# A change to a kernel

A Trainium2 kernel in Tile. Each change is traced through the code before it is run; then its result is given, and at the end why.

## The inputs

From the reference program:

~~~python
D_MODEL = 1024
BATCH = 1
SEQ = 1024
DEPTH = 1
GRID_W = 64
CTX_LEN = 256
N_MIXERS = 4
EPS = 1e-6
N_MOD = 6
FNET_GROUPS = 4
FNET_GROUP_DIM = D_MODEL // FNET_GROUPS
NA_HEADS = 16
NA_HEAD_DIM = D_MODEL // NA_HEADS
NA_WIN_ROWS = 8
NA_WIN_COLS = 16
SG_CHUNK = 128
SG_GROUPS = 4
SG_DIM = D_MODEL
SG_GROUP_DIM = SG_DIM // SG_GROUPS
ATT_HEADS = 16
ATT_KV_HEADS = 4
ATT_GROUP = ATT_HEADS // ATT_KV_HEADS
ATT_HEAD_DIM = D_MODEL // ATT_HEADS
ATT_Q_BLOCK = 128
ROPE_THETA = 10000.0
FFN_DIM = 2816
FFN_CONV = 3
kernel_name = "hybrid_interleaved_diffusion_trunk"
_drawn_inputs = setup_inputs
def setup_inputs(seed: int = 0) -> dict:
    key = jax.random.key(seed)
    ks = iter(jax.random.split(key, 32))
    D = D_MODEL
    inv = D ** -0.5
    n_a, n_b, n_c, n_d = (_layers_using(m) for m in range(N_MIXERS))
    qkv_dim = (ATT_HEADS + 2 * ATT_KV_HEADS) * ATT_HEAD_DIM
    return {
        "x": _normal(next(ks), (BATCH, SEQ, D), 1.0),
        "c": _normal(next(ks), (BATCH, D), 1.0),
        "ctx": _normal(next(ks), (BATCH, CTX_LEN, D), 1.0),
        "c_ctx": _normal(next(ks), (D,), 1.0),
        "w_mod": _normal(next(ks), (DEPTH, D, N_MOD * D), 0.5 * inv),
        "b_mod": _normal(next(ks), (DEPTH, N_MOD * D), 0.01),
        "g_norm_mix": 1.0 + _normal(next(ks), (DEPTH, D), 0.02),
        "g_norm_ffn": 1.0 + _normal(next(ks), (DEPTH, D), 0.02),
        "w_ffn_up": _normal(next(ks), (DEPTH, D, 2 * FFN_DIM), inv),
        "w_ffn_conv": _normal(next(ks), (DEPTH, FFN_CONV, FFN_DIM), FFN_CONV ** -0.5),
        "b_ffn_conv": _normal(next(ks), (DEPTH, FFN_DIM), 0.01),
        "w_ffn_down": _normal(next(ks), (DEPTH, FFN_DIM, D), FFN_DIM ** -0.5),
        "w_fnet_out": _normal(next(ks), (n_a, D, D), inv),
        "w_na_qkv": _normal(next(ks), (n_b, D, 3 * D), inv),
        "na_rel_bias": _normal(next(ks), (n_b, NA_HEADS, 2 * NA_WIN_ROWS - 1, 2 * NA_WIN_COLS - 1), 0.1),
        "w_na_out": _normal(next(ks), (n_b, D, D), inv),
        "w_sg_in": _normal(next(ks), (n_c, D, 2 * SG_DIM), inv),
        "g_sg_v": 1.0 + _normal(next(ks), (n_c, SG_DIM), 0.02),
        "w_sg_spatial": _normal(next(ks), (n_c, SG_GROUPS, SG_CHUNK, SG_CHUNK), SG_CHUNK ** -0.5),
        "b_sg_spatial": 1.0 + _normal(next(ks), (n_c, SG_GROUPS, SG_CHUNK), 0.01),
        "w_sg_out": _normal(next(ks), (n_c, SG_DIM, D), SG_DIM ** -0.5),
        "w_att_qkv": _normal(next(ks), (n_d, D, qkv_dim), inv),
        "g_att_q": 1.0 + _normal(next(ks), (n_d, ATT_HEAD_DIM), 0.02),
        "g_att_k": 1.0 + _normal(next(ks), (n_d, ATT_HEAD_DIM), 0.02),
        "w_att_out": _normal(next(ks), (n_d, ATT_HEADS * ATT_HEAD_DIM, D), (ATT_HEADS * ATT_HEAD_DIM) ** -0.5),
        "g_final": 1.0 + _normal(next(ks), (D,), 0.02),
    }
def setup_inputs(seed=0):
    import zlib
    import numpy as np
    out = dict(_drawn_inputs(seed))
    spreads = {}
    factors = {'b_mod': 5.031, 'g_norm_mix': 8.0, 'g_norm_ffn': 8.0, 'b_ffn_conv': 47.9, 'g_final': 8.168}
    for name, (base, spread) in spreads.items():
        noise = np.random.default_rng([zlib.crc32(name.encode()), seed]).standard_normal(out[name].shape)
        drawn = base * np.exp(spread * noise) if base else spread * noise
        out[name] = jnp.asarray(drawn.astype(out[name].dtype))
    for name, factor in factors.items():
        out[name] = (out[name] * factor).astype(out[name].dtype)
    return out
~~~

## The kernel

This version passes the check below.

~~~python
from contextlib import ExitStack
import numpy as np
import concourse.bass as bass
import concourse.tile as tile
from concourse import mybir
from concourse._compat import with_exitstack
F32 = mybir.dt.float32
F32R = mybir.dt.float32r
AF = mybir.ActivationFunctionType
ALU = mybir.AluOpType
PSUM = bass.MemoryType.PSUM
D = 1024
L = 1024
KT = 8
NCH = 22
EPS = 1e-6
V_BMOD, V_GMIX, V_GFFN, V_GFIN, V_W0, V_W1, V_W2, V_BC, V_C, V_SEL = 0, 48, 56, 64, 72, 94, 116, 138, 160, 168
NV = 171
K_CS, K_SL, K_ID = 0, 512, 544
NK = 672
@with_exitstack
def fourier_ffn_kernel(ctx: ExitStack, tc: tile.TileContext, xf, xs, xt, cb, wmod, vecs, cst, ml, sp, wfa, wfb, wfl, wup,
                       wdn, out):
    nc = tc.nc
    P = 128
    const = ctx.enter_context(tc.tile_pool(name="const", bufs=1, reuse_waits="tile"))
    psum = ctx.enter_context(tc.tile_pool(name="psum", bufs=1, reuse_waits="tile", space=PSUM))
    def bank(name):
        return psum.tile([P, 512], F32, tag="b", bufs=6, name=name)
    def small(name):
        return psum.tile([P, 512], F32, tag="m", bufs=2, name=name)
    vec = const.tile([P, NV], F32, name="vec")
    mods = const.tile([P, 6, KT], F32, name="mods")
    G1 = const.tile([P, KT], F32, name="G1")
    G2 = const.tile([P, KT], F32, name="G2")
    ngt1 = const.tile([P, KT], F32, name="ngt1")
    ones = const.tile([P, P], F32, name="ones")
    nc.vector.memset(ones, 1.0)
    mhalf = const.tile([P, 16], F32, name="mhalf")
    nc.vector.memset(mhalf, -0.5)
    ident = const.tile([P, P], F32, name="ident")
    wu0 = ctx.enter_context(tc.tile_pool(name="wu0", bufs=1, reuse_waits="tile"))
    wm = ctx.enter_context(tc.tile_pool(name="wm", bufs=1, reuse_waits="tile", side="right"))
    pq_pool = tc.tile_pool(name="pq", bufs=1, reuse_waits="tile", side="right")
    pq = pq_pool.__enter__()
    xp_pool = tc.tile_pool(name="xp", bufs=1, reuse_waits="tile", side="right")
    xp = xp_pool.__enter__()
    ck_pool = tc.tile_pool(name="ck", bufs=1, reuse_waits="tile")
    ck = ck_pool.__enter__().tile([P, K_ID], F32, name="ck")
    st_pool = tc.tile_pool(name="stage", bufs=1, reuse_waits="tile")
    st = st_pool.__enter__()
    xst = st.tile([36, D], F32, name="xst")
    spt = st.tile([36, D], F32, name="spt")
    junk0 = st.tile([P, D], F32, name="junk0")
    xraw = [None] * 8
    for k in (1, 3, 5, 7, 0, 2, 4, 6):
        xraw[k] = st.tile([P, D], F32, name=f"xr{k // 4}{k % 4}")
    nc.sync.dma_start(out=xst, in_=xs)
    crow = st.tile([1, D], F32, name="crow")
    nc.sync.dma_start(out=crow, in_=cb)
    cps = [small(f"c{x}") for x in range(2)]
    for x in range(2):
        nc.tensor.matmul(cps[x], lhsT=ones[0:1, :], rhs=crow[:, 512 * x:512 * x + 512], start=True, stop=True)
    for k in range(8):
        nc.sync.dma_start(out=xraw[k], in_=xf[k])
    nc.sync.dma_start(out=spt, in_=sp)
    mls = [xp.tile([P, 512], F32, name=f"mls{i}") for i in range(3)]
    for i in range(3):
        nc.sync.dma_start(out=mls[i], in_=ml[i])
    nc.sync.dma_start(out=vec, in_=vecs)
    nc.sync.dma_start(out=ident, in_=cst[:, K_ID:K_ID + P])
    silc = const.tile([P, D], F32, name="silc")
    sil32 = xp.tile([P, KT, 32], F32, name="sil32")
    nc.gpsimd.memset(sil32, 0.0)
    def stage(name):
        return wm.tile([P, D], F32, tag="wm", bufs=3, name=name)
    loads = [0]
    def wm_load(s, n, late=False):
        if late or loads[0] % 7 < 3:
            t = stage(f"wm{s}{n}")
        else:
            t = wu0.tile([P, D], F32, tag="wu", bufs=4, name=f"wm{s}{n}")
        loads[0] += 1
        nc.sync.dma_start(out=t, in_=wmod[s, n])
        return t
    def mod_bias(s, src):
        nc.vector.tensor_tensor(out=mods[:, s, :], in0=src, in1=vec[:, V_BMOD + 8 * s:V_BMOD + 8 * s + 8], op=ALU.add)
    def mod_tiles(s, lo, hi, late=False):
        for n in range(lo, hi):
            t = wm_load(s, n, late)
            nc.vector.tensor_tensor_reduce(out=t, in0=t, in1=silc, scale=1.0, scalar=0.0, op0=ALU.mult, op1=ALU.add,
                                           accum_out=mods[:, s, n:n + 1])
    def mod_section(s, late=False):
        mod_tiles(s, 0, KT, late)
        mod_bias(s, mods[:, s, :])
    def mod_section_pe(s):
        rows = [small(f"gr{s}{x}") for x in range(2)]
        for q in range(2):
            tiles = []
            for j in range(4):
                if (q, j) == (1, 3):
                    nc.sync.dma_start(out=ck, in_=cst[:, :K_ID])
                tiles.append(wm_load(s, 4 * q + j))
            for x in range(2):
                for j in range(4):
                    nc.tensor.matmul(rows[x][32 * j:32 * j + 32, :], lhsT=sil32[:, 4 * q + j, :],
                                     rhs=tiles[j][:, 512 * x:512 * x + 512], start=(q == 0), stop=(q == 1))
        row = xp.tile([P, D], F32, name=f"row{s}")
        for x in range(2):
            nc.scalar.copy(out=row[:, 512 * x:512 * x + 512], in_=rows[x])
        ps = small(f"gps{s}")
        for n in range(KT):
            nc.tensor.matmul(ps[:, n:n + 1], lhsT=row[:, n * P:(n + 1) * P], rhs=vec[:, V_SEL:V_SEL + 1],
                             start=True, stop=True)
        return ps
    ss = const.tile([P, 9], F32, name="ss")
    rr = const.tile([P, 9], F32, name="rr")
    def rstd_cols(lo, hi, power):
        nc.vector.tensor_scalar(out=rr[:, lo:hi], in0=ss[:, lo:hi], scalar1=1.0 / D, scalar2=EPS,
                                op0=ALU.mult, op1=ALU.add)
        nc.gpsimd.tensor_tensor(out=rr[:, lo:hi], in0=rr[:, lo:hi], in1=power, op=ALU.pow)
    se, de, so, do = (xp.tile([P, D], F32, name=n) for n in ("se", "de", "so", "do"))
    oe, oo = ([xp.tile([P, D], F32, name=f"{n}{i}") for i in range(2)] for n in ("oe", "oo"))
    nc.vector.memset(ss, 1.0)
    def square_sum(i, f):
        src, acc = xraw[4 * i + f], ss[:, 4 * i + f:4 * i + f + 1]
        if f in ((1, 3), (0, 1))[i]:
            junk = st.tile([P, D], F32, tag="z2", bufs=1, name=f"junk{i}{f}")
            nc.vector.tensor_tensor_reduce(out=junk, in0=src, in1=src, scale=1.0, scalar=0.0, op0=ALU.mult,
                                           op1=ALU.add, accum_out=acc)
        else:
            nc.scalar.activation(out=junk0, in_=src, func=AF.Square, accum_out=acc)
    xsr = xp.tile([36, D], F32R, name="xsr")
    spr = xp.tile([36, D], F32R, name="spr")
    halves = (slice(0, 512), slice(512, D))
    ws = {}
    def scaled(i, cs_):
        for f in (0, 2):
            x = xraw[4 * i + f]
            nc.scalar.activation(out=x[:, cs_], in_=x[:, cs_], func=AF.Copy, scale=rr[:, 4 * i + f:4 * i + f + 1])
    def pairs(i, cs_, name, op):
        for n, f in ((name, 0), (name + "2", 2)):
            t = ws[i, n] = st.tile([P, D], F32, tag=n, bufs=1 + (name == "w"), name=f"{n}{i}{cs_.start}")[:, cs_]
            nc.vector.scalar_tensor_tensor(out=t, in0=xraw[4 * i + f + 1][:, cs_],
                                           scalar=rr[:, 4 * i + f + 1:4 * i + f + 2], in1=xraw[4 * i + f][:, cs_],
                                           op0=ALU.mult, op1=op)
    def fold(eng, out, x, y, cs_, op):
        eng.tensor_tensor(out=out[:, cs_], in0=x, in1=y, op=op)
    def odd(i, cs_):
        w, w2 = ws[i, "w"], ws[i, "w2"]
        fold(nc.gpsimd, oe[i], w2, w, cs_, ALU.subtract)
        fold(nc.gpsimd, oo[i], w, w2, cs_, ALU.add)
    def even(i, cs_):
        z, z2 = ws[i, "z"], ws[i, "z2"]
        fold(nc.vector, xraw[4 * i], z, z2, cs_, ALU.add)
        fold(nc.vector, xraw[4 * i + 2], z, z2, cs_, ALU.subtract)
    def both(eng, cs_, f, s_, d_):
        x, y = xraw[f][:, cs_], xraw[4 + f][:, cs_]
        fold(eng, s_, x, y, cs_, ALU.add)
        fold(eng, d_, x, y, cs_, ALU.subtract)
    manual = ExitStack()
    manual.enter_context(tc.manual_schedule(engines={nc.vector.engine}))
    with tc.manual_schedule(engines={nc.gpsimd.engine, nc.scalar.engine}):
        nc.scalar.activation(out=junk0[:36], in_=xst, func=AF.Square, accum_out=ss[:36, 8:9])
        rstd_cols(8, 9, mhalf[:, :1])
        nc.scalar.activation(out=xsr, in_=xst, func=AF.Copy, scale=rr[:36, 8:9])
        nc.vector.scalar_tensor_tensor(out=xsr[32:36], in0=xst[32:36], scalar=rr[32:36, 8:9],
                                       in1=xsr[32:36].bitcast(F32), op0=ALU.mult, op1=ALU.subtract)
        for f in range(4):
            square_sum(0, f)
        rstd_cols(0, 4, mhalf[:, :4])
        full = slice(0, D)
        scaled(0, full)
        for f in range(4):
            square_sum(1, f)
        nc.scalar.copy(out=spr, in_=spt)
        nc.scalar.activation(out=sil32[:, :, 0], in_=vec[:, V_C:V_C + KT], func=AF.Silu)
        pairs(0, full, "w", ALU.subtract)
        fold(nc.gpsimd, oe[0], ws[0, "w2"], ws[0, "w"], full, ALU.subtract)
        rstd_cols(4, 8, mhalf[:, :4])
        fold(nc.gpsimd, oo[0], ws[0, "w"], ws[0, "w2"], full, ALU.add)
        pairs(0, full, "z", ALU.add)
        even(0, full)
        for x, cs_ in enumerate(halves):
            scaled(1, cs_)
            pairs(1, cs_, "w", ALU.subtract)
            odd(1, cs_)
            pairs(1, cs_, "z", ALU.add)
            even(1, cs_)
            both(nc.vector, cs_, 0, se, de)
            both(nc.vector if x else nc.gpsimd, cs_, 2, so, do)
        for x in range(2):
            nc.scalar.activation(out=silc[:, 512 * x:512 * x + 512], in_=cps[x], func=AF.Silu)
    st_pool.__exit__(None, None, None)
    gps1 = mod_section_pe(1)
    ac_pool = tc.tile_pool(name="ac", bufs=1, reuse_waits="tile")
    acp = ac_pool.__enter__()
    ac = [acp.tile([P, 1026], F32, name=f"ac{dt}") for dt in range(KT)]
    dgl = acp.tile([P, KT, 32], F32, name="dgl")
    pst = {}
    def step1_odd(dt, i):
        ds_ = slice(dt * P, (dt + 1) * P)
        if i == 0:
            pst[dt] = bank(f"po{dt}")
            nc.tensor.matmul(pst[dt], lhsT=xsr[:, ds_], rhs=spr[:, 512:], start=True, stop=False)
        for t, c0 in ((oe[i], 0), (oo[i], 256)):
            nc.tensor.matmul(pst[dt][:, c0:c0 + 256], lhsT=t[:, ds_], rhs=mls[i][:, c0:c0 + 256], start=False,
                             stop=(i == 1 and c0 > 0))
        if i == 1:
            nc.scalar.copy(out=ac[dt][:, 2:].rearrange("p (a b) -> p a b", b=512)[:, :, 256:],
                           in_=pst[dt].rearrange("p (a b) -> p a b", b=256))
    def step1_even(dt):
        ds_ = slice(dt * P, (dt + 1) * P)
        ps = bank(f"pe{dt}")
        nc.tensor.matmul(ps, lhsT=xsr[:, ds_], rhs=spr[:, :512], start=True, stop=False)
        for t, o, n, c0 in ((se, 0, 129, 0), (de, 1, 128, 129), (so, 257, 128, 257), (do, 258, 127, 385)):
            nc.tensor.matmul(ps[:, o:o + 2 * n - 1:2], lhsT=t[:, ds_], rhs=mls[2][:, c0:c0 + n], start=False,
                             stop=(t is do))
        nc.gpsimd.memset(ac[dt][:, 257:258], 0.0)
        nc.gpsimd.memset(ac[dt][:, 514:515], 0.0)
        nc.scalar.copy(out=ac[dt][:, 0:257], in_=ps[:, :257])
        nc.scalar.copy(out=ac[dt][:, 515:770], in_=ps[:, 257:])
    for dt in range(3):
        step1_odd(dt, 0)
    for dt in range(KT):
        step1_odd(dt, 1)
        step1_even(dt)
        if dt + 3 < KT:
            step1_odd(dt + 3, 0)
    mod_tiles(0, 0, 5)
    mod_bias(1, gps1[:, :KT])
    nc.vector.scalar_tensor_tensor(out=G1, in0=mods[:, 1, :], scalar=1.0, in1=vec[:, V_GMIX:V_GMIX + 8],
                                   op0=ALU.add, op1=ALU.mult)
    nc.vector.tensor_tensor(out=dgl, in0=ck[:, K_SL:K_SL + 32].unsqueeze(1).broadcast_to([P, KT, 32]),
                            in1=G1.unsqueeze(2).broadcast_to([P, KT, 32]), op=ALU.mult)
    dg = [acp.tile([P, 256], F32, name=f"dg{dt}") for dt in range(KT)]
    for dt in range(KT):
        i = dt % 2
        nc.scalar.activation(out=dg[dt], in_=ck[:, K_CS + 256 * i:K_CS + 256 * i + 256], func=AF.Copy,
                             scale=G1[:, dt:dt + 1])
    mod_tiles(0, 5, 8)
    mod_bias(0, mods[:, 0, :])
    sh1k = const.tile([P, KT], F32, name="sh1k")
    nc.vector.tensor_scalar(out=sh1k, in0=mods[:, 0, :], scalar1=float(L), scalar2=None, op0=ALU.mult)
    xp_pool.__exit__(None, None, None)
    wr_pool = tc.tile_pool(name="wr", bufs=1, reuse_waits="tile", side="right")
    wr = wr_pool.__enter__()
    wx_pool = tc.tile_pool(name="wx", bufs=1, reuse_waits="tile", side="right")
    wx = wx_pool.__enter__()
    W = [[wr.tile([P, 2, D], F32R, name=f"w{g}{x}") for x in "hl"] for g in range(4)]
    wl = wr.tile([P, D], F32R, name="wl")
    units = {}
    def w_prep(k):
        if k >= 16:
            return
        q, g = divmod(k, 4)
        qs = slice(q * 256, q * 256 + 256)
        u = units[k] = wx.tile([P, 3, 256], F32, tag="u", bufs=8, name=f"u{q}{g}")
        nc.sync.dma_start(out=u[:, 0], in_=wfa[g][:, qs])
        nc.sync.dma_start(out=u[:, 2], in_=wfb[g][:, qs])
        nc.gpsimd.tensor_tensor(out=u[:, 1], in0=u[:, 0], in1=u[:, 2], op=ALU.add)
        nc.gpsimd.tensor_tensor(out=u[:, 0], in0=u[:, 0], in1=u[:, 2], op=ALU.subtract)
        nc.scalar.copy(out=W[g][0][:, :, qs], in_=u[:, 0:2])
    def w_lo(*ks, eng=nc.vector):
        for k in ks:
            q, g = divmod(k, 4)
            qs = slice(q * 256, q * 256 + 256)
            hi, lo = W[g]
            eng.tensor_tensor(out=lo[:, :, qs], in0=units[k][:, 0:2], in1=hi[:, :, qs].bitcast(F32),
                                    op=ALU.subtract)
            w_prep(k + 8)
    def w_last(q):
        qs = slice(q * 256, q * 256 + 256)
        wlt = wx.tile([P, 256], F32, tag="wlt", name=f"wlt{q}")
        wlh = wx.tile([P, 256], F32R, tag="wlh", name=f"wlh{q}")
        nc.sync.dma_start(out=wlt, in_=wfl[:, qs])
        nc.scalar.copy(out=wlh, in_=wlt)
        nc.vector.scalar_tensor_tensor(out=wl[:, qs], in0=wlh.bitcast(F32), scalar=vec[:, V_SEL + 1:V_SEL + 2],
                                       in1=wlt, op0=ALU.mult, op1=ALU.add)
    mod_tiles(2, 0, 3)
    for k in range(8):
        w_prep(k)
    ph = [pq.tile([P, 514], F32R, name=f"ph{g}") for g in range(4)]
    pl = [pq.tile([P, 514], F32R, name=f"pl{g}") for g in range(4)]
    qh = [pq.tile([P, 512], F32R, name=f"qh{g}") for g in range(4)]
    ql = [pq.tile([P, 512], F32R, name=f"ql{g}") for g in range(4)]
    p1 = pq.tile([P, 514], F32R, name="p1")
    def split(ps, n, hi, lo, c0):
        nc.scalar.copy(out=hi[:, c0:c0 + n], in_=ps[:, :n])
        nc.vector.tensor_tensor(out=lo[:, c0:c0 + n], in0=ps[:, :n], in1=hi[:, c0:c0 + n].bitcast(F32),
                                op=ALU.subtract)
    l0, l1 = bank("s2l0"), bank("s2l1")
    for i in range(2):
        for ps, n, c0 in ((l0, 258, 0), (l1, 256, 258)):
            for g in range(4):
                dt = 2 * g + i
                nc.tensor.matmul(ps[32 * g:32 * g + 32, :n], lhsT=dgl[:, dt, :], rhs=ac[dt][:, c0:c0 + n],
                                 start=(i == 0), stop=(i == 1 and ps is l1))
    for i in range(2):
        for g in range(4):
            nc.tensor.matmul(l0[32 * g:32 * g + 32, 0:1], lhsT=ck[:, K_SL:K_SL + 32],
                             rhs=sh1k[:, 2 * g + i:2 * g + i + 1], start=False, stop=(i == 1))
    w_lo(0, 1, 2, 3)
    w_last(0)
    mod_tiles(2, 3, 4)
    for ps, n, c0 in ((l0, 258, 0), (l1, 256, 258)):
        p1h = acp.tile([P, 258], F32R, tag="p1h", bufs=1, name=f"p1h{c0}")
        nc.scalar.copy(out=p1h[:, :n], in_=ps[:, :n])
        nc.vector.scalar_tensor_tensor(out=p1[:, c0:c0 + n], in0=p1h[:, :n].bitcast(F32),
                                       scalar=vec[:, V_SEL + 2:V_SEL + 3], in1=ps[:, :n], op0=ALU.mult, op1=ALU.add)
    def gate1():
        mod_tiles(2, 6, 8)
        mod_bias(2, mods[:, 2, :])
        nc.vector.tensor_scalar(out=ngt1, in0=mods[:, 2, :], scalar1=-1.0, scalar2=None, op0=ALU.mult)
    between = [lambda: (w_lo(4, 5, 6, 7, eng=nc.gpsimd), mod_tiles(2, 4, 5)), lambda: mod_tiles(2, 5, 6), gate1,
               lambda: (w_last(1), w_lo(8, 9, 10, 11, eng=nc.gpsimd), mod_tiles(4, 0, 2))]
    for g in range(4):
        p0, p1_, pq_ = bank(f"s2p0_{g}"), bank(f"s2p1_{g}"), bank(f"s2q_{g}")
        for ps, n, c0, k0 in ((p0, 258, 0, 0), (p1_, 256, 258, 0), (pq_, 512, 514, 128)):
            for i in range(2):
                dt = 2 * g + i
                nc.tensor.matmul(ps[:, :n], lhsT=dg[dt][:, k0:k0 + P], rhs=ac[dt][:, c0:c0 + n],
                                 start=(i == 0), stop=(i == 1 and ps is not p0))
            if ps is p0:
                for i in range(2):
                    nc.tensor.matmul(p0[:, 0:1], lhsT=ck[:, K_CS + 256 * i:K_CS + 256 * i + P],
                                     rhs=sh1k[:, 2 * g + i:2 * g + i + 1], start=False, stop=(i == 1))
        split(p0, 258, ph[g], pl[g], 0)
        split(p1_, 256, ph[g], pl[g], 258)
        split(pq_, 512, qh[g], ql[g], 0)
        between[g]()
    ac_pool.__exit__(None, None, None)
    ck_pool.__exit__(None, None, None)
    hp = ctx.enter_context(tc.tile_pool(name="hp", bufs=1, reuse_waits="tile"))
    ha = hp.tile([P, KT, L], F32, name="ha")
    h = [ha[:, dt] for dt in range(KT)]
    tmp = ctx.enter_context(tc.tile_pool(name="tmp", bufs=1, reuse_waits="tile"))
    a2h, a2l = [[None] * 8, [None] * 8], [[None] * 8, [None] * 8]
    def square(acc, src, dt, n, new):
        sq = new() if dt else acc
        nc.scalar.activation(out=sq[:, :n], in_=src, func=AF.Square)
        return sq
    def add_to(acc, sq, n, eng):
        if sq is not acc:
            eng.tensor_tensor(out=acc[:, :n], in0=acc[:, :n], in1=sq[:, :n], op=ALU.add)
    t2 = lambda: tmp.tile([P, 512], F32, tag="t2", bufs=2, name="sq")
    def rstd_col(acc, n):
        q = n // P
        ps = small("ssps")
        for j in range(q):
            nc.tensor.matmul(ps[:, j:j + 1], lhsT=acc[:, j * P:(j + 1) * P], rhs=ones[:, 0:1], start=True, stop=True)
        r = tmp.tile([P, 4], F32, tag="r", bufs=2, name="r")
        nc.vector.tensor_scalar(out=r[:, :q], in0=ps[:, :q], scalar1=1.0 / D, scalar2=EPS, op0=ALU.mult, op1=ALU.add)
        with tc.high_priority():
            nc.gpsimd.tensor_tensor(out=r[:, :q], in0=r[:, :q], in1=mhalf[:, :q], op=ALU.pow)
        return r
    def rstd_diag(r, n, diag):
        for j in range(n // P):
            nc.vector.tensor_scalar(out=diag[:, j * P:(j + 1) * P], in0=ident, scalar1=r[:, j:j + 1], scalar2=None,
                                    op0=ALU.mult)
    def rstd_row(n, diag):
        rb = small("rb")
        nc.tensor.matmul(rb[:, :n], lhsT=ones, rhs=diag[:, :n], start=True, stop=True)
        return rb
    def rstd_bcast(acc, n, diag):
        rstd_diag(rstd_col(acc, n), n, diag)
        return rstd_row(n, diag)
    sacc, ssq = {}, {}
    def fnet_block(blk, then):
        n = 258 if blk == 0 else 256
        pc, qc = (0, 0) if blk == 0 else (258, 256)
        o = 512 * blk
        nl = 257 if blk == 0 else 256
        acc = sacc[blk] = tmp.tile([P, 512], F32, tag="sacc", bufs=1, name=f"sacc{blk}")
        for dt in range(KT):
            ds_ = slice(dt * P, (dt + 1) * P)
            pw, qw = bank(f"pw{blk}{dt}"), bank(f"qw{blk}{dt}")
            k = 0
            for ps, s, ah, al, m, c0 in ((pw, 1, ph, pl, n, pc), (qw, 0, qh, ql, 256, qc)):
                for g in range(4):
                    wh, wlo = W[g][0][:, s], W[g][1][:, s]
                    for x, (lh, rh) in enumerate(((wh, ah[g]), (wh, al[g]), (wlo, ah[g]))):
                        nc.tensor.matmul(ps[:, :m], lhsT=lh[:, ds_], rhs=rh[:, c0:c0 + m],
                                         start=(g == 0 and x == 0), stop=(s == 0 and g == 3 and x == 2))
                if s == 1:
                    nc.tensor.matmul(ps[:, :m], lhsT=wl[:, ds_], rhs=p1[:, c0:c0 + m], start=False, stop=True)
            gp, gn = mods[:, 2, dt:dt + 1], ngt1[:, dt:dt + 1]
            hd = h[dt]
            def upd(dst, src, sc):
                nc.vector.scalar_tensor_tensor(out=dst, in0=src, scalar=sc, in1=dst, op0=ALU.mult, op1=ALU.add)
            first = 1 - blk
            cnt = 256 - first
            rev = lambda t: (t[:, 255:0:-1] if first else t[:, 255::-1])[:, :cnt]
            nc.scalar.activation(out=hd[:, o:o + nl], in_=pw[:, :nl], func=AF.Copy, scale=gp)
            nc.scalar.activation(out=hd[:, o + nl:o + 512], in_=rev(pw), func=AF.Copy, scale=gp)
            upd(hd[:, o:o + 256], qw[:, :256], gn)
            upd(hd[:, o + nl:o + 512], rev(qw), gp)
            nc.gpsimd.dma_start(out=hd[:, o:o + 512], in_=xt[dt][:, o:o + 512], accum_op=ALU.add)
            ssq[blk, dt] = square(acc, hd[:, o:o + 512], dt, 512, t2)
            then(dt)
    def stat(blk, dt):
        add_to(sacc[blk], ssq[blk, dt], 512, nc.gpsimd)
    def norm2(blk, rb, ts, dts=range(KT)):
        o = 512 * blk
        def low(dt):
            nc.vector.scalar_tensor_tensor(out=a2l[blk][dt], in0=ts(dt), scalar=mods[:, 3, dt:dt + 1],
                                           in1=a2h[blk][dt].bitcast(F32), op0=ALU.add, op1=ALU.subtract)
        for dt in dts:
            t = ts(dt)
            nc.vector.scalar_tensor_tensor(out=t, in0=h[dt][:, o:o + 512], scalar=G2[:, dt:dt + 1], in1=rb,
                                           op0=ALU.mult, op1=ALU.mult)
            nc.scalar.activation(out=a2h[blk][dt], in_=t, func=AF.Identity, bias=mods[:, 3, dt:dt + 1])
            if dt:
                low(dt - 1)
        if dts and dt == KT - 1:
            low(dt)
    manual.enter_context(tc.manual_schedule(engines={nc.gpsimd.engine}))
    def while_even(dt):
        if dt > 1:
            stat(0, dt - 2)
        if dt < 4:
            if dt:
                w_lo(*((12,), (13, 14), (15,))[dt - 1])
            mod_tiles(4, 2 + dt, 3 + dt)
        elif dt < 6:
            mod_tiles(4, 2 + dt, 3 + dt)
            mod_tiles(3, dt - 4, dt - 3)
        else:
            mod_tiles(3, dt - 4, dt - 3)
        if dt in (1, 3):
            w_last(2 + dt // 2)
        if dt == 5:
            mod_bias(4, mods[:, 4, :])
            nc.vector.scalar_tensor_tensor(out=G2, in0=mods[:, 4, :], scalar=1.0, in1=vec[:, V_GFFN:V_GFFN + 8],
                                           op0=ALU.add, op1=ALU.mult)
    fnet_block(0, while_even)
    wx_pool.__exit__(None, None, None)
    a2_pool = ctx.enter_context(tc.tile_pool(name="a2e", bufs=1, reuse_waits="tile"))
    for dt in range(KT):
        a2h[0][dt] = a2_pool.tile([P, 512], F32R, name=f"a2h0_{dt}")
        a2l[0][dt] = a2_pool.tile([P, 512], F32R, name=f"a2l0_{dt}")
    def load_up_hi(n):
        raw = stage(f"wur{n}")
        if n == 3:
            hi = fp.tile([P, D], F32R, tag="wdh", bufs=3, name=f"wuh{n}")
            lo = fp.tile([P, D], F32R, tag="wdl", bufs=3, name=f"wul{n}")
        else:
            pool, bufs = (fp, 2) if n % 3 == 2 else (wu0, 4)
            hi = pool.tile([P, D], F32R, tag="wu", bufs=bufs, name=f"wuh{n}")
            lo = pool.tile([P, D], F32R, tag="wu", bufs=bufs, name=f"wul{n}")
        nc.sync.dma_start(out=raw, in_=wup[n])
        nc.scalar.copy(out=hi, in_=raw)
        return raw, hi, lo
    def load_up_lo(raw, hi, lo):
        nc.vector.tensor_tensor(out=lo, in0=raw, in1=hi.bitcast(F32), op=ALU.subtract)
        return hi, lo
    def load_up(n):
        return load_up_lo(*load_up_hi(n))
    ups = {}
    even, tb = [], []
    even_t = lambda dt: tb[0][:, 512 * (dt % 2):512 * (dt % 2) + 512]
    def while_odd(dt):
        if dt == 0:
            stat(0, 6)
            stat(0, 7)
        if dt < 2:
            mod_tiles(3, 4 + 2 * dt, 6 + 2 * dt)
            if dt == 1:
                ups[0, 0], ups[0, 1] = load_up_hi(0), load_up_hi(1)
        elif dt == 2:
            mod_bias(3, mods[:, 3, :])
            even.append(rstd_col(sacc[0], 512))
        elif dt == 3:
            tb.append(stage("tb"))
            diag = tb[0][:, 512:]
            ups[0, 0] = load_up_lo(*ups[0, 0])
            rstd_diag(even[0], 512, diag)
            even.append(rstd_row(512, diag))
        else:
            norm2(0, even[1], even_t, {4: (), 5: (0, 1), 6: (2, 3), 7: (4, 5)}[dt])
        if dt > 1:
            stat(1, dt - 2)
        if dt == 7:
            ups[0, 1] = load_up_lo(*ups[0, 1])
            norm2(0, even[1], even_t, (6, 7))
    fnet_block(1, while_odd)
    wr_pool.__exit__(None, None, None)
    pq_pool.__exit__(None, None, None)
    fp = ctx.enter_context(tc.tile_pool(name="ffn", bufs=1, reuse_waits="tile", side="right"))
    for dt in range(KT):
        a2h[1][dt] = fp.tile([P, 512], F32R, name=f"a2h1_{dt}")
        a2l[1][dt] = fp.tile([P, 512], F32R, name=f"a2l1_{dt}")
    def load_dn(c):
        raw = stage(f"wdr{c}")
        (th, tl), bufs = (("wu", "wu"), 2) if c == NCH - 1 else (("wdh", "wdl"), 3)
        hi = fp.tile([P, D], F32R, tag=th, bufs=bufs, name=f"wdh{c}")
        lo = fp.tile([P, D], F32R, tag=tl, bufs=bufs, name=f"wdl{c}")
        nc.sync.dma_start(out=raw, in_=wdn[c * P:(c + 1) * P, :])
        nc.scalar.copy(out=hi, in_=raw)
        nc.vector.tensor_tensor(out=lo, in0=raw, in1=hi.bitcast(F32), op=ALU.subtract)
        return hi, lo
    def up_group(w, blk, name, new=bank):
        hi, lo = w
        ps = new(name)
        for dt in range(KT):
            ds_ = slice(dt * P, (dt + 1) * P)
            for x, (lh, rh) in enumerate(((hi, a2h[blk][dt]), (hi, a2l[blk][dt]), (lo, a2h[blk][dt]))):
                nc.tensor.matmul(ps, lhsT=lh[:, ds_], rhs=rh, start=(dt == 0 and x == 0),
                                 stop=(dt == KT - 1 and x == 2))
        return ps
    def gate(c, gps, vps):
        col = lambda base: vec[:, base + c:base + c + 1]
        u = []
        for blk in range(2):
            t = tmp.tile([P, 512], F32, tag="t2", bufs=2, name=f"cv{blk}")
            own, oth = gps[blk], gps[1 - blk]
            nc.scalar.activation(out=t, in_=own, func=AF.Identity, scale=col(V_W1), bias=col(V_BC))
            full, part = (V_W2, V_W0) if blk == 0 else (V_W0, V_W2)
            nc.vector.scalar_tensor_tensor(out=t, in0=oth, scalar=col(full), in1=t, op0=ALU.mult, op1=ALU.add)
            d, s = (slice(1, 512), slice(0, 511)) if blk == 0 else (slice(0, 511), slice(1, 512))
            nc.vector.scalar_tensor_tensor(out=t[:, d], in0=oth[:, s], scalar=col(part), in1=t[:, d],
                                           op0=ALU.mult, op1=ALU.add)
            nc.scalar.activation(out=t, in_=t, func=AF.Silu)
            nc.vector.tensor_tensor(out=t, in0=t, in1=vps[blk], op=ALU.mult)
            uh = fp.tile([P, 512], F32R, tag=f"uh{blk}", bufs=4, name=f"uh{c}{blk}")
            ul = fp.tile([P, 512], F32R, tag=f"ul{blk}", bufs=4, name=f"ul{c}{blk}")
            nc.scalar.copy(out=uh, in_=t)
            nc.vector.tensor_tensor(out=ul, in0=t, in1=uh.bitcast(F32), op=ALU.subtract)
            u.append((uh, ul))
        return u
    def down_mm(us, wds, dt, blk, ps, c0=0, m=512):
        ds_ = slice(dt * P, (dt + 1) * P)
        n = len(us)
        for j in range(n):
            (uh, ul), (hi, lo) = us[j][blk], wds[j]
            for x, (lh, rh) in enumerate(((hi, uh), (hi, ul), (lo, uh))):
                nc.tensor.matmul(ps, lhsT=lh[:, ds_], rhs=rh[:, c0:c0 + m], start=(j == 0 and x == 0),
                                 stop=(j == n - 1 and x == 2))
    def down_add(ps, dt, o, m):
        hd = h[dt][:, o:o + m]
        nc.vector.scalar_tensor_tensor(out=hd, in0=ps, scalar=mods[:, 5, dt:dt + 1], in1=hd, op0=ALU.mult,
                                       op1=ALU.add)
        return hd
    def down_group(us, wds, dt, blk):
        ps = small("dn")
        down_mm(us, wds, dt, blk, ps)
        down_add(ps, dt, 512 * blk, 512)
    order = [(dt, blk) for blk in range(2) for dt in range(KT)]
    pend = []
    prev = None
    for p in range(NCH // 2):
        cs = (2 * p, 2 * p + 1)
        us, wds = [], []
        def one(c, kind, blk):
            key = (c, kind)
            if key not in ups:
                ups[key] = load_up(2 * c + kind)
            if blk is None:
                return None
            return up_group(ups[key], blk, f"u{c}_{kind}_{blk}", small if (c, blk) == (1, 1) else bank)
        def interleave(n):
            for _ in range(min(n, len(pend))):
                down_group(prev[0], prev[1], *pend.pop(0))
        res = {}
        if p == 0:
            seq = [(c, k, b) for b in range(2) for c in cs for k in range(2)]
        else:
            seq = [(c, k, b) for c in cs for k in range(2) for b in range(2)]
        for i, (c, k, b) in enumerate(seq):
            res[c, k, b] = one(c, k, b)
            if p == 0 and i == 0:
                stat(1, 6)
                stat(1, 7)
                rb1 = rstd_bcast(sacc[1], 512, t2())
                one(cs[0], 1, None)
                one(cs[1], 0, None)
                one(cs[1], 1, None)
                t1 = [t2(), t2()]
                norm2(1, rb1, lambda dt: t1[dt % 2])
                manual.close()
                mod_section(5, late=True)
            interleave(2 if p < NCH // 2 - 1 or i < 6 else 1)
            if i in ((5, 7) if p == 0 else (3, 7)):
                c = cs[len(us)]
                us.append(gate(c, [res[c, 0, 0], res[c, 0, 1]], [res[c, 1, 0], res[c, 1, 1]]))
                wds.append(load_dn(c))
        interleave(2)
        assert not pend
        prev = (us, wds)
        pend = list(order)
    parts = ((0, 0, 512), (1, 0, 256), (1, 256, 256))
    accs = [wu0.tile([P, D], F32, tag="wu", bufs=4, name=f"facc{b}") for b in range(3)]
    diags = [wu0.tile([P, D], F32, tag="wu", bufs=4, name="fdiag0"), accs[1][:, 512:], accs[2][:, 512:]]
    rings = [lambda: stage("sq"), lambda: stage("sq"), t2]
    sqs, rs, rbs = {}, {}, {}
    gfin = lambda dt: vec[:, V_GFIN + dt:V_GFIN + dt + 1]
    def last_down(b, dt):
        blk, c0, m = parts[b]
        ps = bank("dn")[:, :m]
        down_mm(prev[0], prev[1], dt, blk, ps, c0, m)
        hd = down_add(ps, dt, 512 * blk + c0, m)
        sqs[b, dt] = square(accs[b], hd, dt, m, rings[b])
        if b == 0:
            nc.scalar.activation(out=hd, in_=hd, func=AF.Copy, scale=gfin(dt))
    def last_add(b, dt):
        add_to(accs[b], sqs[b, dt], parts[b][2], nc.gpsimd if b == 1 else nc.vector)
    def last_col(b):
        rs[b] = rstd_col(accs[b], parts[b][2])
    def last_diag(b):
        rstd_diag(rs[b], parts[b][2], diags[b])
    def last_row(b):
        rbs[b] = rstd_row(parts[b][2], diags[b])
        if b == 0:
            nc.scalar.copy(out=diags[0][:, 512:], in_=rbs[0])
    def last_norm(b, dts):
        blk, c0, m = parts[b]
        o = 512 * blk + c0
        for dt in dts:
            hd = h[dt][:, o:o + m]
            if b == 0:
                nc.gpsimd.tensor_tensor(out=hd, in0=hd, in1=diags[0][:, 512:], op=ALU.mult)
            else:
                nc.vector.scalar_tensor_tensor(out=hd, in0=hd, scalar=gfin(dt), in1=rbs[b][:, :m], op0=ALU.mult,
                                               op1=ALU.mult)
            if dt % 2:
                nc.sync.dma_start(out=out[dt - 1:dt + 1, :, o:o + m].rearrange("k p l -> p k l"),
                                  in_=ha[:, dt - 1:dt + 1, o:o + m])
    with tc.manual_schedule(engines={nc.tensor.engine, nc.vector.engine, nc.gpsimd.engine}):
        for dt in range(KT):
            last_down(0, dt)
            if dt:
                last_add(0, dt - 1)
        for dt in range(KT):
            last_down(1, dt)
            if dt == 0:
                last_add(0, 7)
            elif dt == 3:
                last_col(0)
            elif dt == 5:
                last_diag(0)
            elif dt == 7:
                last_row(0)
            if dt:
                last_add(1, dt - 1)
        for dt in range(KT):
            last_down(2, dt)
            if dt:
                last_add(2, dt - 1)
            if dt == 0:
                last_add(1, 7)
                last_norm(0, (0, 1))
            elif dt == 3:
                last_col(1)
            elif dt == 6:
                last_diag(1)
            elif dt == 7:
                last_row(1)
                last_norm(0, (2, 3))
        last_norm(0, (4, 5))
        last_add(2, 7)
        last_col(2)
        last_norm(1, range(3))
        last_diag(2)
        last_row(2)
        last_norm(0, (6, 7))
        last_norm(1, range(3, KT))
        last_norm(2, range(KT))
def _consts():
    p, k = np.arange(128)[:, None], np.arange(256)[None, :]
    ml = np.zeros((3, 128, 512))
    for i, l in enumerate((p + 1, 255 - p)):
        t = 2 * np.pi * ((l * (2 * k + 1)) % 1024) / 1024
        ml[i] = np.concatenate([np.cos(t), -np.sin(t)], axis=1)
    t = lambda k: 2 * np.pi * (((p + 1) * 2 * k[None, :]) % 1024) / 1024
    ml[2] = np.concatenate([np.cos(t(np.arange(0, 257, 2))), np.cos(t(np.arange(1, 256, 2))),
                            np.sin(t(np.arange(1, 256, 2))), np.sin(t(np.arange(2, 256, 2)))], axis=1)
    sp = np.zeros((36, 1024))
    sg = (-1.0) ** np.arange(257)
    for r in (0, 32):
        sp[r:r + 2, 0:257] = 1
        sp[r + 2:r + 4, 0:257] = sg
        sp[r, 512:768] = 1
        sp[r + 1, 512:768] = -1
        sp[r + 2, 768:] = sg[:256]
        sp[r + 3, 768:] = -sg[:256]
    cst = np.zeros((128, NK))
    j = np.arange(128)[None, :]
    for i in range(2):
        d = (np.arange(128) + 128 * i)[:, None]
        cst[:, K_CS + 256 * i:K_CS + 256 * i + 128] = np.cos(2 * np.pi * ((d * j) % 256) / 256) / 512
        cst[:, K_CS + 256 * i + 128:K_CS + 256 * i + 256] = np.sin(2 * np.pi * ((d * j) % 256) / 256) / 512
    cst[:, K_SL:K_SL + 3] = ((-1.0) ** np.arange(128) / 512)[:, None]
    cst[:, K_ID:K_ID + 128] = np.eye(128)
    f = np.float32
    return ml.astype(f), sp.astype(f), cst.astype(f)
def _layout(inp):
    f = np.float32
    x = np.asarray(inp["x"])[0]
    xf = np.zeros((8, 128, D), f)
    for i, l in enumerate((np.arange(1, 129), np.arange(255, 128, -1))):
        for j, t in enumerate((l, 512 + l, 512 - l, 1024 - l)):
            xf[4 * i + j, :len(l)] = x[t]
    xs = np.zeros((36, D), f)
    xs[0:4] = xs[32:36] = x[[0, 512, 256, 768]]
    eo = np.concatenate([np.arange(0, L, 2), np.arange(1, L, 2)])
    xt = np.ascontiguousarray(x.T[:, eo]).reshape(KT, 128, L)
    col = lambda v: np.asarray(v).reshape(-1, 128).T
    p32 = np.arange(128) % 32
    masks = np.stack([p32 == 0, -1.0 * (p32 == 1), -1.0 * (p32 == 2)], axis=1).astype(f)
    conv = np.asarray(inp["w_ffn_conv"])[0]
    vecs = np.concatenate([col(inp["b_mod"]), col(inp["g_norm_mix"]), col(inp["g_norm_ffn"]),
                           col(inp["g_final"]), col(conv[0]), col(conv[1]), col(conv[2]), col(inp["b_ffn_conv"]), col(inp["c"]),
                           masks], axis=1)
    wf = np.asarray(inp["w_fnet_out"])[0].reshape(4, 256, D)
    wfa = wf[:, :128]
    wfb = np.zeros((4, 128, D), f)
    wfb[:, 1:] = wf[:, :128:-1]
    wfl = np.zeros((128, D), f)
    for g in range(4):
        wfl[32 * g:32 * g + 3] = wf[g, 128]
    wu = np.asarray(inp["w_ffn_up"])[0].reshape(KT, 128, 2, NCH, 128)
    wu = wu.transpose(3, 2, 1, 0, 4).reshape(2 * NCH, 128, D)
    wm = np.ascontiguousarray(np.asarray(inp["w_mod"])[0].T).reshape(6, KT, 128, D)
    wm[1] = np.asarray(inp["w_mod"])[0][:, D:2 * D].reshape(KT, 128, D)
    ml, sp, cst = _consts()
    return {"xf": xf, "xs": xs, "xt": xt, "cb": np.asarray(inp["c"]), "wmod": wm, "vecs": vecs, "cst": cst, "ml": ml,
            "sp": sp, "wfa": wfa, "wfb": wfb, "wfl": wfl, "wup": wu, "wdn": np.asarray(inp["w_ffn_down"])[0]}
def kernel(**inputs):
    import concourse.bacc as bacc
    from concourse.bass_utils import run_bass_kernel_spmd
    nc = bacc.Bacc("TRN2", target_bir_lowering=False, num_devices=1)
    arrays, args = {}, []
    for name, a in _layout(inputs).items():
        a = np.ascontiguousarray(a)
        arrays[f"in_{name}"] = a
        args.append(nc.dram_tensor(f"in_{name}", a.shape, mybir.dt.from_np(a.dtype), kind="ExternalInput").ap())
    args.append(nc.dram_tensor("out_0", (KT, 128, L), F32, kind="ExternalOutput").ap())
    with tile.TileContext(nc, schedule_with_timeline_sim=True) as tc:
        fourier_ffn_kernel(tc, *args)
    r = run_bass_kernel_spmd(nc, [arrays], core_ids=[0])
    got = r.results[0]["out_0"].reshape(D, 2, 512)
    return np.ascontiguousarray(got.transpose(2, 1, 0)).reshape(1, L, D)
~~~

## The check

Each version is built for the chip and then run in the instruction-level simulator with its race detector on. The run must end, and the outputs must be finite and agree with the reference within bounds. A version can fail by a data race, a semaphore race, a deadlock, NaN or inf, wrong values, a read of memory that it has not written, or a refusal by the build. The simulator fills memory that was never written with NaN and refuses most reads of bytes that still belong to an earlier tile. Tile gives a tile its slot at its first write; tiles of one tag take their slots in the order in which the code first writes them, while other ready work may be reordered; a deadlock over slots is found when the kernel is built. The race detector takes semaphore waits and drains, with what follows from them, as order. Queue order serves between TensorE's matmuls and transposes, except in the row-tile case below; on another engine it does not order a compute instruction's write after an earlier compute instruction's read, whatever the distance. It also counts as data races, when nothing orders them, two engines on one PSUM bank and 32-partition quadrant, reads included; two matmuls from different row tiles of one tiling mode into one bank and quadrant; and two Pool instructions in which different Q7 cores both read or both write the same 16 partitions, the cores being counted from each operand's start partition. A wait on an engine's compute instruction covers its earlier compute instructions. Most reads of SBUF or PSUM bytes last written under another tensor's name are refused, padding included.

## Change 1, to the kernel above

~~~diff
--- before.py
+++ after.py
@@ -57,13 +57,15 @@
         xraw[k] = st.tile([P, D], F32, name=f"xr{k // 4}{k % 4}")
     nc.sync.dma_start(out=xst, in_=xs)
     crow = st.tile([1, D], F32, name="crow")
-    nc.sync.dma_start(out=crow, in_=cb)
     cps = [small(f"c{x}") for x in range(2)]
     for x in range(2):
         nc.tensor.matmul(cps[x], lhsT=ones[0:1, :], rhs=crow[:, 512 * x:512 * x + 512], start=True, stop=True)
     for k in range(8):
         nc.sync.dma_start(out=xraw[k], in_=xf[k])
-    nc.sync.dma_start(out=spt, in_=sp)
+        if k == 3:
+            nc.sync.dma_start(out=spt, in_=sp)
+        if k == 3:
+            nc.sync.dma_start(out=crow, in_=cb)
     mls = [xp.tile([P, 512], F32, name=f"mls{i}") for i in range(3)]
     for i in range(3):
         nc.sync.dma_start(out=mls[i], in_=ml[i])
@@ -124,7 +126,7 @@
     nc.vector.memset(ss, 1.0)
     def square_sum(i, f):
         src, acc = xraw[4 * i + f], ss[:, 4 * i + f:4 * i + f + 1]
-        if f in ((1, 3), (0, 1))[i]:
+        if i == 0 and f % 2:
             junk = st.tile([P, D], F32, tag="z2", bufs=1, name=f"junk{i}{f}")
             nc.vector.tensor_tensor_reduce(out=junk, in0=src, in1=src, scale=1.0, scalar=0.0, op0=ALU.mult,
                                            op1=ALU.add, accum_out=acc)
@@ -169,18 +171,20 @@
         for f in range(4):
             square_sum(0, f)
         rstd_cols(0, 4, mhalf[:, :4])
-        full = slice(0, D)
-        scaled(0, full)
-        for f in range(4):
+        nc.scalar.copy(out=spr, in_=spt)
+        square_sum(1, 0)
+        for cs_ in halves:
+            scaled(0, cs_)
+        for f in range(1, 4):
             square_sum(1, f)
-        nc.scalar.copy(out=spr, in_=spt)
         nc.scalar.activation(out=sil32[:, :, 0], in_=vec[:, V_C:V_C + KT], func=AF.Silu)
-        pairs(0, full, "w", ALU.subtract)
-        fold(nc.gpsimd, oe[0], ws[0, "w2"], ws[0, "w"], full, ALU.subtract)
-        rstd_cols(4, 8, mhalf[:, :4])
-        fold(nc.gpsimd, oo[0], ws[0, "w"], ws[0, "w2"], full, ALU.add)
-        pairs(0, full, "z", ALU.add)
-        even(0, full)
+        for x, cs_ in enumerate(halves):
+            pairs(0, cs_, "w", ALU.subtract)
+            odd(0, cs_)
+            pairs(0, cs_, "z", ALU.add)
+            even(0, cs_)
+            if x == 0:
+                rstd_cols(4, 8, mhalf[:, :4])
         for x, cs_ in enumerate(halves):
             scaled(1, cs_)
             pairs(1, cs_, "w", ALU.subtract)
@@ -420,7 +424,7 @@
             stat(0, dt - 2)
         if dt < 4:
             if dt:
-                w_lo(*((12,), (13, 14), (15,))[dt - 1])
+                w_lo(*((), (12, 13), (14, 15))[dt - 1])
             mod_tiles(4, 2 + dt, 3 + dt)
         elif dt < 6:
             mod_tiles(4, 2 + dt, 3 + dt)
@@ -451,8 +455,8 @@
         nc.sync.dma_start(out=raw, in_=wup[n])
         nc.scalar.copy(out=hi, in_=raw)
         return raw, hi, lo
-    def load_up_lo(raw, hi, lo):
-        nc.vector.tensor_tensor(out=lo, in0=raw, in1=hi.bitcast(F32), op=ALU.subtract)
+    def load_up_lo(raw, hi, lo, eng=nc.vector):
+        eng.tensor_tensor(out=lo, in0=raw, in1=hi.bitcast(F32), op=ALU.subtract)
         return hi, lo
     def load_up(n):
         return load_up_lo(*load_up_hi(n))
@@ -474,6 +478,7 @@
             tb.append(stage("tb"))
             diag = tb[0][:, 512:]
             ups[0, 0] = load_up_lo(*ups[0, 0])
+            ups[0, 1] = load_up_lo(*ups[0, 1], eng=nc.gpsimd)
             rstd_diag(even[0], 512, diag)
             even.append(rstd_row(512, diag))
         else:
@@ -481,7 +486,6 @@
         if dt > 1:
             stat(1, dt - 2)
         if dt == 7:
-            ups[0, 1] = load_up_lo(*ups[0, 1])
             norm2(0, even[1], even_t, (6, 7))
     fnet_block(1, while_odd)
     wr_pool.__exit__(None, None, None)
@@ -579,15 +583,15 @@
                 norm2(1, rb1, lambda dt: t1[dt % 2])
                 manual.close()
                 mod_section(5, late=True)
-            interleave(2 if p < NCH // 2 - 1 or i < 6 else 1)
+            interleave(2 if p < NCH // 2 - 1 else i < 2)
             if i in ((5, 7) if p == 0 else (3, 7)):
                 c = cs[len(us)]
                 us.append(gate(c, [res[c, 0, 0], res[c, 0, 1]], [res[c, 1, 0], res[c, 1, 1]]))
                 wds.append(load_dn(c))
-        interleave(2)
+        interleave(2 if p < NCH // 2 - 1 else KT)
         assert not pend
-        prev = (us, wds)
-        pend = list(order)
+        before, prev = prev, (us, wds)
+        pend = order[:KT] if p == NCH // 2 - 2 else list(order)
     parts = ((0, 0, 512), (1, 0, 256), (1, 256, 256))
     accs = [wu0.tile([P, D], F32, tag="wu", bufs=4, name=f"facc{b}") for b in range(3)]
     diags = [wu0.tile([P, D], F32, tag="wu", bufs=4, name="fdiag0"), accs[1][:, 512:], accs[2][:, 512:]]
@@ -597,13 +601,14 @@
     def last_down(b, dt):
         blk, c0, m = parts[b]
         ps = bank("dn")[:, :m]
-        down_mm(prev[0], prev[1], dt, blk, ps, c0, m)
+        us, wds = (before[0] + prev[0], before[1] + prev[1]) if blk else prev
+        down_mm(us, wds, dt, blk, ps, c0, m)
         hd = down_add(ps, dt, 512 * blk + c0, m)
         sqs[b, dt] = square(accs[b], hd, dt, m, rings[b])
         if b == 0:
             nc.scalar.activation(out=hd, in_=hd, func=AF.Copy, scale=gfin(dt))
     def last_add(b, dt):
-        add_to(accs[b], sqs[b, dt], parts[b][2], nc.gpsimd if b == 1 else nc.vector)
+        add_to(accs[b], sqs[b, dt], parts[b][2], nc.vector)
     def last_col(b):
         rs[b] = rstd_col(accs[b], parts[b][2])
     def last_diag(b):
@@ -634,36 +639,36 @@
             last_down(1, dt)
             if dt == 0:
                 last_add(0, 7)
+            elif dt == 1:
+                last_col(0)
             elif dt == 3:
-                last_col(0)
+                last_diag(0)
             elif dt == 5:
-                last_diag(0)
-            elif dt == 7:
                 last_row(0)
             if dt:
                 last_add(1, dt - 1)
+        last_norm(0, range(4))
         for dt in range(KT):
             last_down(2, dt)
             if dt:
                 last_add(2, dt - 1)
             if dt == 0:
                 last_add(1, 7)
-                last_norm(0, (0, 1))
+            elif dt == 1:
+                last_col(1)
+                last_norm(0, range(4, KT))
             elif dt == 3:
-                last_col(1)
-            elif dt == 6:
                 last_diag(1)
-            elif dt == 7:
+            elif dt == 5:
                 last_row(1)
-                last_norm(0, (2, 3))
-        last_norm(0, (4, 5))
+            if dt > 4:
+                last_norm(1, (dt - 5,))
         last_add(2, 7)
         last_col(2)
-        last_norm(1, range(3))
+        last_norm(1, range(3, 6))
         last_diag(2)
         last_row(2)
-        last_norm(0, (6, 7))
-        last_norm(1, range(3, KT))
+        last_norm(1, range(6, KT))
         last_norm(2, range(KT))
 def _consts():
     p, k = np.arange(128)[:, None], np.arange(256)[None, :]
~~~

### Trace

1. The diff, hunk by hunk.
- Load hunk: the crow DMA leaves its place before the `cps` loop. It reappears after the spt DMA, inside the xraw loop at `k == 3`. spt moves ahead of xraw[4].
- `square_sum`: for i=1 all four sums go to ScalarE through junk0. Tag "z2" loses two junk tiles.
- Manual block: spr is copied earlier, `scaled(0)` and `pairs(0)` run in halves, and `rstd_cols(4, 8)` follows the first half.
- `while_even`: the `w_lo` units become (), (12, 13), (14, 15).
- `load_up_lo` takes an engine; ups[0, 1] moves to gpsimd at dt 3.
- Pair loop: the last pair's interleave counts, `before`, and `pend` of 8.
- `last_down` sums four chunks for blk 1; `last_add` is always on vector.
- Final schedule: col, diag, row and norm are reordered.

2. crow, writer against reader. The code now creates `crow = st.tile([1, D], F32, name="crow")`, then allocates `cps`, then runs x=0: `nc.tensor.matmul(cps[x], lhsT=ones[0:1, :], rhs=crow[:, 512 * x:512 * x + 512], ...)` over columns 0:512, and x=1 over 512:1024. Only afterwards does the loop over k run: k=0, 1, 2 load xraw only, and k=3 loads xraw[3], spt, then `nc.sync.dma_start(out=crow, in_=cb)`. Could another line write crow before the matmuls? The name appears at the tile call, the matmul and the DMA only. The tile call writes nothing. So in code order both matmuls read 4 KiB on partition 0 that nothing has written.

3. Could the scheduler put the DMA ahead of the matmuls? Dependencies are recorded from the order in which the code accesses the tile. A read followed by a write is a write-after-read: the DMA must wait for the matmuls, which is the wrong direction for the data. Other ready work may be reordered, but this edge points from matmul to DMA. TensorE is not in the manual schedule there, and manual scheduling would not invert the edge either. crow also obtains its slot at its first write, which is now the later DMA, so at the matmuls it owns no bytes holding data. What they read was never written, or belongs to nothing valid; the simulator fills such memory with NaN and refuses foreign bytes. This is a read-before-write whichever way the engines interleave.

4. What would follow if the read were let through? `cps` feeds `nc.scalar.activation(out=silc..., in_=cps[x], func=AF.Silu)`, and silc feeds every `mod_tiles` reduction: mods 0, 2, 3, 4 and 5. NaN would reach the output, but the read itself comes first.

5. spt and spr. spt is written by its DMA before `nc.scalar.copy(out=spr, in_=spt)`, in code order. It closes.

6. Halves of stream 0. Tags "w" and "w2" have two buffers, "z" and "z2" one. Order of first writes in z2: junk01, junk03, z2 for half 0, z2 for half 1, then stream 1. Does z for half 1 wait on something later? It needs even(0, half 0) done, which precedes it on VectorE. For half 0, `pairs(0, cs_, "z", ...)` reads xraw[0][:, 0:512], and `even` then overwrites that range; half 1 is untouched. `w` half 1 is a second buffer, and stream 1's w half 0 waits for `odd(0, half 0)` on gpsimd. Gpsimd reaches it first, since `rstd_cols(4, 8)` comes after it in code, and that call's inputs are ScalarE sums. `scaled(0, ...)` in halves precedes the pairs in code. No cycle appears.

7. `w_lo` with an empty tuple does nothing; 12 to 15 are still all visited once, and `w_prep(k + 8)` returns for k of 8 or more. W for all 16 units is written before fnet_block reads it? Block 0's matmul at dt reads columns dt*128; units 12 to 15 are columns 768:1024, read at dt 6 and 7, and their low parts are written from `while_even` at dt 2 and 3, their high parts earlier, by `w_prep`. That is before, in code.

8. `load_up_lo` on gpsimd: raw, hi and lo all lie in SBUF, so no PSUM operand reaches Pool. The stage tag "wm" has three buffers: wur0, wur1 and tb. wur1 is now released earlier. It closes.

9. The last two pairs. At the end of p=9 `pend` is order[:8], all blk 0. At p=10, i=0 and i=1 drain one each, since `i < 2` is True and counts as 1; later trips drain 0; the tail drains min(8, 6) = 6. Sum 8, so the assert holds. `before` is then pair 9 and `prev` is pair 10. For blk 1 four chunks stay alive: uh1 and ul1 have four buffers, chunks 18 to 21. Tags wdh and wdl have three: 18, 19, 20; chunk 21 uses fp tag "wu" with two, one for hi and one for lo. Four chunks fit. Blk 0 gets pair 9 from `down_group` and pair 10 from `last_down`, so no term is counted twice.

10. Final schedule. `last_row(1)` at dt 5 precedes `last_norm(1, (0,))` in the same trip; later trips cover 1 and 2, then 3 to 5, then 6 and 7. Tag "m" has two slots: rb1 holds one through the last norm of part 1, while ssps2 takes the other and frees it to `rstd_col`. rb2 then needs that slot, and it is free. Each output column pair is stored once, after an odd dt.

11. Weighing. The only fault that survives is the one in steps 2 and 3: crow is read by two matmuls before its only writer, on every schedule. Because the first thing met is a read of bytes never written, the forecast is a refused read, ahead of any NaN in the output; a refusal already while building is the nearest alternative.

Verdict before the run: it reads memory that it has not written, or goes out of bounds (chance of passing: 3 in 100).

### Result

The version read memory that it had not written, or went out of bounds.

~~~text
RuntimeError: Attempt to read data for sbuf tensor crow_102 (id: 26) accessed memory that's uninitialized
~~~

## Trying a fix

Steps 2 and 3 found this fault: `crow_102` is the `crow` tile, and the `cps` matmuls read it in code before its only DMA. The repair must put that write first. Moving the matmuls below the loads does so and keeps the DMA at `k == 3`.

~~~diff
--- before.py
+++ after.py
@@ -58,7 +58,4 @@
     nc.sync.dma_start(out=xst, in_=xs)
     crow = st.tile([1, D], F32, name="crow")
-    cps = [small(f"c{x}") for x in range(2)]
-    for x in range(2):
-        nc.tensor.matmul(cps[x], lhsT=ones[0:1, :], rhs=crow[:, 512 * x:512 * x + 512], start=True, stop=True)
     for k in range(8):
         nc.sync.dma_start(out=xraw[k], in_=xf[k])
@@ -67,4 +64,7 @@
         if k == 3:
             nc.sync.dma_start(out=crow, in_=cb)
+    cps = [small(f"c{x}") for x in range(2)]
+    for x in range(2):
+        nc.tensor.matmul(cps[x], lhsT=ones[0:1, :], rhs=crow[:, 512 * x:512 * x + 512], start=True, stop=True)
     mls = [xp.tile([P, 512], F32, name=f"mls{i}") for i in range(3)]
     for i in range(3):
~~~

Both matmuls now follow the DMA in code, so each waits for its data. They remain the first writers of tag "m", ahead of `gr10` and `gr11`, and no space total changes. The first fault may have hidden one in the half-wise stream 0 or the reordered tail, but the slot counts close: four `uh1` tiles, three `wdh` plus one `wu`, and `rb2` in the slot `ssps` leaves. A pass is likely. Chance of passing: 88 in 100.

The patched version passed the check.

The run confirms that with the `cps` matmuls below the load loop the check passes; the patched version was not run on a chip. The patch cures the fault: the write of `crow` now precedes both reads in code, and no more order is added than that data needs. Nothing of the change is given up. Putting the DMA back above the matmuls would also mend it, but would take back that move.

## Why change 1 failed

Tile takes dependencies from the order in which the code accesses a tile, so a read that stands before the only write makes the write wait and leaves the read without data. Before the change, the DMA stood above the `cps` loop, and that place alone gave the matmuls their wait. The rule is Tile's; the check's text supplies the refusal of unwritten reads.

A chip would be harmed too (not run): the matmuls would take whatever stale SBUF held, and `silc` multiplies each tile in `mod_tiles`, so the modulations made there (all but section 1, which comes from `sil32`) would be wrong.

The trace in hindsight. The trace's forecast was right. Step 2 decided it by listing every line that names `crow`, and step 3 closed the escape through reordering.

Step 6 holds where it says "Tags "w" and "w2" have two buffers": in `bufs=1 + (name == "w")` the `name` is the argument of `pairs`, which is "w" for both tags of that call, while `n` only picks the tag. So w2 of half 1 takes a second buffer too, and the first wait on `odd(0, ...)` of half 0 comes with stream 1, as the step says.

Step 10's count of the two slots of tag "m" holds as well: `rb1` keeps one, and `rb2` follows the last `ssps` in the other.

The patched version keeps every other edit of the change and passed, which bears out the conclusions of steps 5 to 10 under this check.

To carry over. When a change to a Tile kernel moves a write of a tile, by a DMA or by an engine, or moves a read of it, find the first line that reads what the write produces and confirm that the write still stands above it in the code, since Tile takes a read that stands before a write as meant to come first.
